# A change to a kernel

A Trainium2 kernel in Tile. Each change is traced through the code before it is run; then its result is given, and at the end why.

## The inputs

From the reference program:

~~~python
D_MODEL = 1024
BATCH = 1
SEQ = 512
DEPTH = 1
CHUNK = 128
A_GROUPS = 8
A_WIDTH = 1024
A_GROUP_DIM = A_WIDTH // A_GROUPS
N_HEADS = 8
N_KV_HEADS = 2
HEAD_DIM = 128
IDX_HEADS = 8
IDX_DIM = 64
TOPK_MAX = 256
Q_BLOCK = 128
ROPE_THETA = 500000.0
ROT_DIM = HEAD_DIM // 4
IDX_ROT_DIM = IDX_DIM // 4
D_FF = -(-8 * D_MODEL // (3 * 256)) * 256
EPS = 1e-6
NEG_INF = -1e30
IN_SIZES = (A_WIDTH, A_WIDTH, N_HEADS * HEAD_DIM, N_KV_HEADS * HEAD_DIM,
            N_KV_HEADS * HEAD_DIM, IDX_HEADS * IDX_DIM, IDX_DIM, IDX_HEADS,
            D_MODEL, D_MODEL)
IN_COLS = sum(IN_SIZES)
kernel_name = "hybrid_gated_gmlp_dsa_block"
_drawn_inputs = setup_inputs
def setup_inputs(seed: int = 0) -> dict:
    key = jax.random.key(seed)
    ks = jax.random.split(key, 24)
    f32 = jnp.float32
    nrm = lambda k_, shape, scale: jax.random.normal(k_, shape, f32) * scale
    d = D_MODEL
    x = jax.random.normal(ks[0], (BATCH, SEQ, d), f32)
    c = jax.random.normal(ks[1], (BATCH, d), f32)
    offset = jax.random.randint(ks[2], (BATCH, 1), 0, 1024, dtype=jnp.int32)
    positions = offset + jnp.arange(SEQ, dtype=jnp.int32)[None, :]
    return {
        "x": x,
        "c": c,
        "positions": positions,
        "w_ada": nrm(ks[3], (DEPTH, d, 6 * d), 0.5 * d ** -0.5),
        "b_ada": nrm(ks[4], (DEPTH, 6 * d), 0.02),
        "norm1_g": 1.0 + nrm(ks[5], (DEPTH, d), 0.02),
        "w_in": nrm(ks[6], (DEPTH, d, IN_COLS), d ** -0.5),
        "gmlp_ln_g": 1.0 + nrm(ks[7], (DEPTH, A_WIDTH), 0.02),
        "gmlp_ln_b": nrm(ks[8], (DEPTH, A_WIDTH), 0.02),
        "gmlp_w_s": nrm(ks[9], (DEPTH, A_GROUPS, CHUNK, CHUNK), 0.5 * CHUNK ** -0.5),
        "gmlp_b_s": 1.0 + nrm(ks[10], (DEPTH, A_GROUPS, CHUNK), 0.02),
        "idx_k_ln_g": 1.0 + nrm(ks[11], (DEPTH, IDX_DIM), 0.02),
        "idx_k_ln_b": nrm(ks[12], (DEPTH, IDX_DIM), 0.02),
        "w_proj_a": nrm(ks[13], (DEPTH, A_WIDTH, d), A_WIDTH ** -0.5),
        "w_proj_b": nrm(ks[14], (DEPTH, N_HEADS * HEAD_DIM, d), (N_HEADS * HEAD_DIM) ** -0.5),
        "w_out": nrm(ks[15], (DEPTH, d, d), d ** -0.5),
        "norm2_g": 1.0 + nrm(ks[16], (DEPTH, d), 0.02),
        "w_ffn_in": nrm(ks[17], (DEPTH, d, 2 * D_FF), d ** -0.5),
        "w_ffn_out": nrm(ks[18], (DEPTH, D_FF, d), D_FF ** -0.5),
        "final_norm_g": 1.0 + nrm(ks[19], (d,), 0.02),
    }
def setup_inputs(seed=0):
    import zlib
    import numpy as np
    out = dict(_drawn_inputs(seed))
    spreads = {}
    factors = {'b_ada': 2.858,
     'norm1_g': 8.0,
     'gmlp_ln_g': 8.0,
     'gmlp_ln_b': 8.0,
     'gmlp_b_s': 8.0,
     'idx_k_ln_g': 8.0,
     'idx_k_ln_b': 8.0,
     'norm2_g': 8.0,
     'final_norm_g': 2.837}
    for name, (base, spread) in spreads.items():
        noise = np.random.default_rng([zlib.crc32(name.encode()), seed]).standard_normal(out[name].shape)
        drawn = base * np.exp(spread * noise) if base else spread * noise
        out[name] = __import__('jax').numpy.asarray(drawn.astype(out[name].dtype))
    for name, factor in factors.items():
        out[name] = (out[name] * factor).astype(out[name].dtype)
    return out
~~~

## The kernel

This version passes the check below. Parts that the changes do not touch are left out, as marked.

~~~python
import math
from collections import deque
from contextlib import ExitStack
import concourse.bass as bass
import concourse.tile as tile
from concourse import mybir
from concourse._compat import with_exitstack
F32 = mybir.dt.float32
F32R = mybir.dt.float32r
I32 = mybir.dt.int32
AF = mybir.ActivationFunctionType
OP = mybir.AluOpType
AX = mybir.AxisListType
S = 512
D = 1024
DFF = 2816
# ... lines 17 to 23 left out
def block_kernel(ctx: ExitStack, tc: tile.TileContext, x, x_t, c_row, positions, w_ada_t, w_first, w_in, w_blocks,
# ... lines 25 to 30 left out
    base = ctx.enter_context(tc.tile_pool(name="base", bufs=1))
    psum = ctx.enter_context(tc.tile_pool(name="psum", bufs=1, space=bass.MemoryType.PSUM))
    x, out = x[0], out[0]
    w_in, w_ffn_in, w_ffn_out = w_in[0], w_ffn_in[0], w_ffn_out[0]
    w_pa, w_pb, w_o = w_proj_a[0], w_proj_b[0], w_out[0]
# ... lines 36 to 59 left out
    def pair(dims, off=0):
        letters = "abcd"[:len(dims)]
        return tuple(base.tile([128, 1088], F32R, name=t, tag=t, bufs=3)[:, off:off + 1024].rearrange(
            f"p ({' '.join(letters)}) -> p {' '.join(letters)}", **dict(zip(letters[1:], dims[1:])))
            for t in ("hi", "lo"))
    def add_w(src, kts, c0, n, lo=None, where=None):
        stream.append(dict(kind="w", src=src, kts=kts, c0=c0, n=n, lo=lo or V, where=where))
        wseq.append(len(stream) - 1)
        return len(stream) - 1
    def add_m(dma, fn, early=False, mid=True):
        stream.append(dict(kind="m", fn=fn, dma=dma, early=early, mid=not early and mid))
        return len(stream) - 1
    def issue(i):
# ... lines 73 to 77 left out
        elif e["kind"] == "m" and e["mid"]:
            raw = (base if e["mid"] == "acc" else mid).tile([128, 1024], F32, name="mraw", tag=e["mid"], bufs=1)
# ... lines 80 to 85 left out
        if e["where"] in (16, 48):
# ... lines 87 to 89 left out
        k0, nk, n = e["kts"][0], len(e["kts"]), e["n"]
        src = e["src"][k0 * 128:(k0 + nk) * 128, :]
# ... lines 92 to 94 left out
        for c0, cn in (e["c0"] if isinstance(e["c0"], tuple) else ((e["c0"], n),)):
            SY.dma_start(v[:, :, o:o + cn], src[:, c0:c0 + cn].rearrange("(j p) n -> p j n", p=128))
            o += cn
    def prep(i):
# ... lines 99 to 103 left out
        if e["where"] in (None, 16, 48):
            hi, lo = pair((1024,), e["where"] or 0)
        elif isinstance(e["where"], tuple):
            hi, lo = (at_line(base, t, (1024,), F32R, "wx") for t in e["where"])
        else:
            t = at_line(ffn[0], e["where"], (2, 1024), F32R, "wx", 128 * (e["where"] == "E1"))
            hi, lo = t[:, 0], t[:, 1]
        if i == W1[0]:
            V.tensor_copy(hi[:, :m], e["raw"][:, :m])
        else:
            A.activation(hi[:, :m], e["raw"][:, :m], AF.Copy)
        if e["lo"] == "later":
            e["do"] = lambda: V.tensor_sub(lo[:, :m], e["raw"][:, :m], f(hi[:, :m]))
        else:
            e["lo"].tensor_sub(lo[:, :m], e["raw"][:, :m], f(hi[:, :m]))
        chunk[i] = (e["view"](hi), e["view"](lo))
    def ensure(upto):
        upto = min(upto, len(stream) - 1, st["limit"] - 1)
        while True:
            for i in range(st["prep"], min(st["prep"] + 16, len(stream), st["limit"])):
                if "raw" in stream[i]:
                    continue
                if room(i):
                    issue(i)
                elif stream[i]["kind"] == "w" or not stream[i]["mid"]:
                    break
            if st["prep"] > upto:
                break
            prep(st["prep"])
            st["prep"] += 1
    def room(i):
        e = stream[i]
        pend = stream[st["prep"]:i]
        if e["kind"] == "m" and e["early"]:
            return sum(p["kind"] == "m" for p in pend) < 8
        if e["kind"] == "m" and e["mid"]:
            return all(p["kind"] == "w" for p in pend) and len(pend) <= 1
        return sum(p["kind"] == "w" or not (p["early"] or p["mid"]) for p in pend) < RAWB
    def get(i, ahead=2):
        k = wseq.index(i)
        ensure(wseq[min(k + ahead, len(wseq) - 1)])
        return chunk[i]
    cols = tiny.tile([128, 96], F32, name="cols")
    A.dma_start(cols[:, 0:83], small)
    n1c, bsh1, bsc1 = cols[:, 0:8], cols[:, 8:16], cols[:, 16:24]
    bsh2, bsc2, n2c = cols[:, 24:32], cols[:, 32:40], cols[:, 40:48]
    igc, ibc = cols[:, 48:49], cols[:, 49:50]
    freq = cols[:, 50:51]
    lngc, lnbc = cols[:, 67:75], cols[:, 75:83]
    bgate = {2: cols[:, 51:59], 5: cols[:, 59:67]}
    ident = tiny.tile([128, 128], F32, name="ident")
    mid_stack = ExitStack()
    mid = mid_stack.enter_context(tc.tile_pool(name="mid", bufs=1))
    vmid = mid_stack.enter_context(tc.tile_pool(name="vmid", bufs=1))
    ffn = []
    for k in range(8):
        at_line(base, f"S2_{k}", (1024,), F32, "home")
    base.tile([128, 16], F32, name="fill")
    scb = base.tile([128, D], F32, name="scb")
    vmid.tile([128, 16], F32, name="fill")
    def s2pair(k, dt=F32R, name="s2"):
        return at_line(base, f"S2_{k}", (2, S), dt, f"{name}{k}")
    G1 = tiny.tile([128, 2, 8], F32, name="G1")
    Gc = tiny.tile([128, 2, 16], F32, name="Gc")
    GG = {2: tiny.tile([128, 8], F32, name="GG2"), 5: tiny.tile([128, 8], F32, name="GG5")}
    pc = []
    def dot(sec, kt, col, bias, after=lambda: None):
        def dma(raw):
            SY.dma_start(raw, w_ada_t[sec * D + kt * 128:sec * D + (kt + 1) * 128, :])
        def fn(raw):
            for o, c in ((slice(0, 512), pc[0]), (slice(512, D), pc[1])) if (sec, kt) == (0, 0) else ((slice(0, D), scb),):
                V.tensor_tensor_reduce(out=raw[:, o], in0=raw[:, o], in1=c, scale=1.0,
                                       scalar=col if o.start else bias, op0=OP.mult, op1=OP.add, accum_out=col)
            after()
        return dma, fn
    def mod_w(kt):
        o = slice(kt, kt + 1)
        yield dot(0, kt, G1[:, 0, o], bsh1[:, o])
        yield dot(1, kt, G1[:, 1, o], bsc1[:, o])
    def mod_sec(sec):
        for kt in range(8):
            o = slice(kt, kt + 1)
            if sec == 3:
                yield dot(3, kt, Gc[:, 1, 8 + kt:9 + kt], bsh2[:, o])
            elif sec == 4:
                yield dot(4, kt, Gc[:, 1, o], bsc2[:, o],
                          (lambda: V.tensor_mul(Gc[:, 1, 0:8], Gc[:, 1, 0:8], n2c)) if kt == 7 else lambda: None)
            else:
                yield dot(sec, kt, GG[sec][:, o], bgate[sec][:, o],
                          (lambda: sec_done.append((sec, tick[0] + 2))) if kt == 7 else lambda: None)
    def group(src, c0, n=256, K=8, mods=None, pool=False, where=None, nm=1, mraw="A2"):
        ids = []
        for k0 in range(0, K, 4):
            ids.append(add_w(src, list(range(k0, min(K, k0 + 4))), c0, n,
                             P if pool == 2 or pool and k0 % 8 == 0 else V, where.pop(0) if where else None))
            for _ in range(nm if isinstance(nm, int) else nm[k0 // 4]):
                m = next(mods, None) if mods is not None else None
                if m is not None:
                    add_m(*m, mid=mods is mm_ and (mraw[k0 // 4] if isinstance(mraw, tuple) else mraw))
        return ids
    W1M, W1 = [], []
    mods1 = [mod_w(kt) for kt in range(8)]
    for c in "00w11w22w33w44w55w66w77w":
        if c == "w":
            W1.append(add_w(w_first, [len(W1)], 0, D, "later"))
        else:
            W1M.append(add_m(*next(mods1[int(c)]), True))
    W_Q = [group(w_in, 3584 + 256 * g) for g in range(2)]
    W_VKI = [add_w(w_in, kts, ((3328, 256), (4096, 72)), 328) for kts in ([0, 1, 2], [3, 4, 5], [6, 7])]
    W_Q += [group(w_in, 2048 + 256 * 3)]
    def mods_mid():
        for sec in (2, 3, 4):
            yield from mod_sec(sec)
# ... lines 217 to 223 stand in the diff
    def x_moves(r):
        for n, add, k in ((1, 0, 0), (3, 0, 1), (1, 1, 1), (3, 1, 2), (2, 0, None), (2, 1, 2), (4, 0, None), (4, 1, 3)):
            src = xsum[r, n // 2] if k is None else blk(r, k)
            yield lambda n=n, add=add, src=src, r=r: P.dma_start(xsum[r, n], src, max_dma_last_dim=1024,
                                                                 **(dict(accum_op=OP.add) if add else {}))
    xq = [list(x_moves(r)) for r in range(3)]
    xm = [xq[r][n] for r, n in ((0, 0), (0, 1), (0, 2), (0, 3), (1, 0), (0, 4), (1, 1), (0, 5), (1, 2), (0, 6), (1, 3), (0, 7),
                                (1, 4), (2, 0), (1, 5), (2, 1), (1, 6), (2, 2), (1, 7), (2, 3), (2, 4), (2, 5), (2, 6), (2, 7))]
    def x_move():
        if xm:
            xm.pop(0)()
    W_X, W_PA = [], []
    for r in range(3):
        W_X.append([])
# ... lines 238 to 248 stand in the diff
            gdt.append(base.tile([128, 1024], F32, name="mraw", tag=("acc", "hs4")[len(gdt) % 2], bufs=1))
            gd[len(gdt) - 1][0](gdt[-1])
    def gd_run(k):
        if 0 <= k < len(gd):
            gd[k][1](gdt[k])
    W_PB = [group(w_pb, 256 * g, mods=mm_, nm=((0, 1), (1, 1), (1, 0), (0, 0))[g], mraw="k_hi") for g in range(4)]
    W_O = [add_w(w_o, [k0, k0 + 1], 512 * h, 512, V, where) for h, k0, where in
           ((0, 4, ("S2_0", "S2_1")), (0, 6, ("S2_4", "S2_5")), (1, 4, ("S2_2", "S2_3")), (1, 6, ("S2_6", "S2_7")))]
    mg = mod_sec(5)
    wh = ["E5", "E6", "E0", "E1"]
    W_F = [group(w_ffn_in, c, where=wh) for c in (0, DFF)]
    st["limit"] = len(stream)
    KZ = ([0, 1, 2, 3, 4, 5, 6, 7, 12, 13, 20], [8, 9, 10, 11, 16, 17, 18, 19, 14, 15, 21])
    NZ = 6
    rsd = dram.tile([8, 128], F32, name="rsd")
    wsum = {n: dram.tile([11 * 128, 512], F32, name=f"wsum{n}") for n in (1, 2, 3, 4)}
    gdr = {n: dram.tile([8, 128], F32, name=f"gdr{n}") for n in (2, 5)}
    W_Z = {}
    def add_z(key):
        W_Z[key] = []
        for c in range(NZ):
            if key in wsum:
                src, k0, c0 = wsum[key], 2 * c, 0
            else:
                src, k0, c0 = w_ffn_out, KZ[key[0]][2 * c], key[1] * 512
            W_Z[key].append(add_w(src, [k0, k0 + 1][:1 + (c < 5)], c0, 512,
                                  where=("S2_4", "S2_5") if (key, c) == ((1, 1), NZ - 1) else None))
    for key in ((0, 0), 1, 2, (1, 0), 3, 4, (1, 1)):
        add_z(key)
    def wsum_steps():
        def step(c, *moves):
            n_ = 256 if c < 5 else 128
            o = slice(256 * c, 256 * c + n_)
            def fn():
                for n, add, src in moves:
                    if isinstance(src, tuple):
                        k = KZ[src[0]][2 * c] * 128
                        src = w_ffn_out[k:k + n_, 512 * src[1]:512 * src[1] + 512]
                    else:
                        src = wsum[src][o]
                    if add:
                        P.dma_start(wsum[n][o], src, accum_op=OP.add)
                    else:
                        P.dma_start(wsum[n][o], src)
            return fn
        parts = [[step(c, *m) for m in (
            ((1, 0, (0, 0)), (3, 0, (0, 1))), ((1, 1, (0, 1)), (3, 1, (1, 1))), ((2, 0, 1),), ((2, 1, (1, 1)),),
            ((4, 0, 2),), ((4, 1, (1, 0)),))] for c in range(NZ)]
        order = sum(parts, [])
        return [fn for k in range(0, len(order), 4) for fn in order[k:k + 4] + [None]]
    wsteps = wsum_steps()
    def wstep():
        fn = wsteps.pop(0) if wsteps else None
        if fn:
            k = 20 + sum(w is not None for w in wsteps)
            t = sm[:, k:k + 1]
            A.activation(t, freq, AF.Copy)
            P.tensor_copy(t, t)
            fn()
    assert next(mm_, None) is None
    sec_done = []
    tick = [0]
    crow = mid.tile([128, D], F32, name="crow", tag="G0", bufs=1)
    A.dma_start(crow[0:1], c_row)
    A.dma_start(ident, consts)
    xT = [mid.tile([128, 4, S], F32, name=f"xT{i}", tag=f"P{i}", bufs=1) for i in range(2)]
    xk = [xT[kt // 4][:, kt % 4] for kt in range(8)]
    xt = [base.tile([128, D], F32, name=f"x{i}", tag=f"X{i}", bufs=1) for i in range(4)]
    for i in range(4):
        SY.dma_start(xt[i], x[i * 128:(i + 1) * 128, :])
    def load_xk(kt):
        SY.dma_start(xk[kt], x_t[kt * 128:(kt + 1) * 128, :])
    for kt in range(3):
        issue(W1M[2 * kt])
        issue(W1M[2 * kt + 1])
        issue(W1[kt])
        if kt:
            load_xk(kt + 1)
    posi = mid.tile([128, 128], I32, name="posi", tag="A0", bufs=1)
    P.dma_start(posi, positions)
    sm = tiny.tile([128, 64], F32, name="sm")
    mhalf = tiny.tile([128, 8], F32, name="mhalf")
    ones = mid.tile([128, 128], F32, name="ones", tag="A3", bufs=1)
    tiny.tile([128, 16], F32, name="fill")
    P.memset(ones, 1.0)
    P.memset(mhalf, -0.5)
    def t512(name, dt=F32):
        return base.tile([128, 512], dt, name=name, tag="t512", bufs=3)
    def rstd(dst, src, n, scale):
        P.tensor_scalar(dst, src, scale, EPS, op0=OP.mult, op1=OP.add)
# ... lines 339 to 345 left out
    ch = chain.append
# ... lines 347 to 361 left out
    sn = mid.tile([128, 4, 128], F32, name="sn", tag="A2", bufs=1)
# ... lines 363 to 379 left out
    def run_chain(n):
        for _ in range(n):
# ... lines 382 to 410 left out
    def stage_E(kt, src, between=lambda: None):
# ... lines 412 to 416 left out
    def keep_warm(n):
        for _ in range(n):
# ... lines 419 to 451 left out
    rbs = base.tile([128, 512], F32, name="rbs", tag="acc", bufs=1)
# ... lines 453 to 506 left out
    kf = mid.tile([128, 2, S], F32, name="kf", tag="k_hi", bufs=1)
# ... lines 508 to 544 left out
    def k_b():
        kv.extend((mid.tile([128, 2, S], F32R, name="k_hi", tag="k_lo", bufs=1),
# ... lines 547 to 576 left out
    def h_block(key, j):
        if key[0] == "A":
            o = slice(256 * (key[1] == "2"), 256 * (key[1] == "2") + 256)
            return tuple(t[:, o] for t in hT[4 * (key[2] == "2") + j])
        return tuple(next(t[:, j - a] for t, a, n in part_ if a <= j < a + n) for part_ in HS[key])
    kit = base.tile([128, 4, 64], F32, name="kit", tag="acc", bufs=1)
    kin = mid.tile([128, 4, 128], F32, name="kin", tag="A2", bufs=1)
# ... lines 584 to 604 left out
    ki_t = mid.tile([128, 2, S], F32R, name="ki_t", tag="A3", bufs=1)
# ... lines 606 to 608 left out
    def ki_T():
        kp.append(bank(6, "kiT"))
        for tk in range(4):
            T.transpose(kp[0][:, tk * 128:(tk + 1) * 128], kin[:, tk], ident)
    def ki_a():
        p = kp[0]
        kr.append(base.tile([128, S], F32, name="kr", tag="acc", bufs=1))
# ... lines 616 to 664 left out
    def opt_b(ids, K, rhs, banks, evac, per_chunk=None, post=None, midway=None, step=None, ahead=2, t0=0):
        pb = [bank(b, "pb") for b in banks]
        for i in ids:
# ... lines 668 to 671 left out
            for j, kt in enumerate(kts):
                for m in range(2):
                    cc = slice(m * 128, (m + 1) * 128)
                    mm3(pb[m][:, t0:], (hi[:, j, cc], lo[:, j, cc]), tuple(t[:, t0:] for t in rhs[kt]), kt == 0,
                        kt == K - 1)
# ... lines 677 to 680 left out
            if i == W_PB[3][-1]:
# ... lines 682 to 687 left out
    def opt_a_mm(o, tk, hi, lo, kts, lhs, K, first=True):
        for j, kt in enumerate(kts):
            a = tuple(t[:, tk * 128:(tk + 1) * 128] for t in lhs[kt])
            mm3(o, a, (hi[:, j], lo[:, j]), kt == 0 and first, kt == K - 1, skip_group_check=True)
# ... lines 692 to 722 left out
    def vki():
        pv.extend(bank(b, f"pv{i}") for i, b in enumerate((4, 5, 6, 7)))
        for ci, i in enumerate(W_VKI):
# ... lines 726 to 728 left out
            for tk in range(4):
                for j, kt in enumerate(kts):
                    a = tuple(t[:, tk * 128:(tk + 1) * 128] for t in hT[kt])
# ... lines 732 to 769 left out
    def rs_in():
        late["bsb"] = mid.tile([128, 8, 128], F32, name="bsb", tag="A3", bufs=1)
# ... lines 772 to 778 left out
    def load_ws():
        late["wmT"] = mid.tile([128, 8, 128], F32, name="wmT", tag="A2", bufs=1)
# ... lines 781 to 794 left out
    for _ in range(16):
        bg.append((1.4, topk_max))
        bg.append((1.4, topk_replace))
    for i in (3, 2, 1):
        bg.append((0.5, lambda i=i: topk_end(i)))
# ... lines 800 to 845 left out
    def mix_ev(m):
# ... lines 847 to 852 left out
        def hi():
            A.activation(yT[m][0], y, AF.Copy)
            ylow.append(lambda: V.tensor_sub(yT[m][1], y, f(yT[m][0])))
        ylate.append((austep[0] - 1, hi))
# ... lines 857 to 866 left out
    def au_tasks():
# ... lines 868 to 886 left out
        for _ in range(BG.get(s, 0)):
# ... lines 888 to 906 left out
    for g in range(2):
        opt_b(W_AU[g], 8, hT, nbanks(), au_evac(g), au_tasks, au_post)
    aun = [(i, hp) for i in (3, 2, 1, 0) for hp in range(4)]
    AS = {}
# ... lines 911 to 918 left out
        src = qf[hp][:, :, i * 128:(i + 1) * 128]
# ... lines 920 to 926 left out
    def pa_evac(g):
        def ev(pb):
# ... lines 929 to 936 left out
            else:
                pa_last.append(mul)
# ... lines 939 to 941 left out
    def xround(r, evac):
# ... lines 943 to 951 left out
        for p, (key, z, start) in enumerate(X_STEPS):
# ... lines 953 to 966 left out
            elif p == 2:
                seed_(2, 1)
                zlate.append(lambda: V.tensor_add(Z[1], Z[1], kept[3]))
            elif p == 3:
                evac(0, Z[0])
            elif p == 4:
                keep_(2)
                zlate.append(lambda: (V.tensor_sub(Z[3], Z[3], kept[2]), evac(3, Z[3])))
# ... lines 975 to 979 left out
    def x_evac(to, k0, fn, name):
        t = {}
        def ev(z, zb):
            c, th = z % 2, z // 2
            if c not in t:
                t[c] = mid.tile([128, 2, S], F32, name=name, tag=f"A{c}", bufs=1)
                for m in range(2):
                    to[k0 + 2 * c + m] = t[c][:, m]
            A.activation(t[c][:, :, 256 * th:256 * th + 256], zb, fn)
        return ev
    for r in range(3):
        xround(r, x_evac(sig, 4 * r - 4, AF.Sigmoid, "sg") if r else x_evac(ub, 4, AF.Gelu_apprx_tanh, "u"))
        for g in (2 * r - 2, 2 * r - 1) if r else ():
            opt_b(W_PA[g], 8, yT, ((0, 1), (2, 3), (0, 1), (4, 5))[g], pa_evac(g), au_tasks, au_post)
    k_hi, k_lo = kv
# ... lines 995 to 997 left out
    def at_qk(u):
# ... lines 999 to 1001 left out
        for e in range(2):
# ... lines 1003 to 1008 left out
            mm3(p[:, :nn], (qh[:, e], ql[:, e]), (k_hi[:, g, :nn], k_lo[:, g, :nn]), True, True)
# ... lines 1010 to 1034 left out
        pt, mx = AS["p", u]
        for e in range(2):
            A.activation(pt[e][:, :n], pt[e][:, :n], AF.Copy, scale=mx[:, 6 + e:7 + e])
    def at_T(u):
        i, hp = aun[u]
        pt, _ = AS["p", u]
        th = mid.tile([128, 4, 2, 128], F32R, name="th", tag="A2", bufs=1)
        tl = mid.tile([128, 4, 2, 128], F32R, name="tl", tag="A3", bufs=1)
        AS["t", u] = (th, tl)
        ev = []
        for s0 in range(0, i + 1, 2):
            ns = min(2, i + 1 - s0)
            p = bank(4 + s0 // 2, "pT")
            for s in range(ns):
                for e in range(2):
                    T.transpose(p[:, (s * 2 + e) * 128:(s * 2 + e + 1) * 128],
                                pt[e][:, (s0 + s) * 128:(s0 + s + 1) * 128], ident)
            o = th[:, s0:s0 + ns].rearrange("p s e n -> p (s e n)")
            ol = tl[:, s0:s0 + ns].rearrange("p s e n -> p (s e n)")
            ev.append((o, ol, p[:, :ns * 256]))
        return ev
    def at_pv(u):
        i, hp = aun[u]
        th, tl = AS["t", u]
        g = hp // 2
        p = bank(6, "pv")
        for s in range(i + 1):
            mm3(p[:, :256], (v_hi[:, s, g * 128:(g + 1) * 128], v_lo[:, s, g * 128:(g + 1) * 128]),
                (th[:, s].rearrange("p e n -> p (e n)"), tl[:, s].rearrange("p e n -> p (e n)")),
                s == 0, s == i)
        o = slice(i * 128, (i + 1) * 128)
        pp = p[:, :256].rearrange("p (e n) -> p e n", e=2)
        return S2B[hp][:, :, o], S2B[4 + hp][:, :, o], pp
    NU = len(aun)
    gbp = {}
    def gb_part(n, ahead=2):
        for k in range(gbn[0], min(gbn[0] + n, 32)):
            g, kt = divmod(k, 8)
            i = W_GB[g][kt // 4]
            hi, lo = get(i, ahead)
            if k % 2 == 0:
                mbank[0] = (7, 1, 0, 7)[g]
                sec_tasks()
            if kt == 0:
                gbp[g] = [bank(b, "pgb") for b in ((0, 1), (7, 0), (1, 7), (0, 1))[g]]
            for m in range(2):
                cc = slice(m * 128, (m + 1) * 128)
                mm3(gbp[g][m], (hi[:, kt % 4, cc], lo[:, kt % 4, cc]), hT[kt], kt == 0, kt == 7)
            if kt == 7:
                for m in range(2):
                    A.activation(gbt[g][:, m], gbp[g][m], AF.Copy)
        gbn[0] += n
    run_bg(1000)
    gd_load()
    gd_load()
    GBN = [1, 2, 2, 1, 1, 1, 2, 2, 2, 2, 2, 2, 2, 2, 2, 2, 2, 2, 0]
    gbn = [0]
    for s in range(NU + 3):
        if s >= 3:
            yh, yl, pp = at_pv(s - 3)
            A.activation(yh, pp, AF.Copy)
            V.tensor_sub(yl, pp, f(yh))
        if s < NU:
            at_qk(s)
            at_soft_a(s)
        if 1 <= s <= NU:
            mx = AS["p", s - 1][1]
            V.reciprocal(mx[:, 6:8], mx[:, 4:6])
        if s < NU:
            if s == 0:
                pa_last[0]()
                at_split(2)
        if 2 <= s <= NU + 1:
            for o, ol, p in at_T(s - 2):
                A.activation(o, p, AF.Copy)
                V.tensor_sub(ol, p, f(o))
        if 1 <= s <= NU:
            at_soft_b(s - 1)
        low = at_split(s + 2, True) if 0 < s < NU - 2 else lambda: None
        if s < NU:
# ... lines 1115 to 1122 stand in the diff
        A.activation(gbt[g], gbt[g], AF.Sigmoid)
    for i in range(4):
        xt[i] = base.tile([128, D], F32, name=f"xr{i}", tag=f"X{i}", bufs=1)
        P.dma_start(xt[i], x[i * 128:(i + 1) * 128, :])
    mT, om, ow, oraw = {}, {}, {}, {}
    omw, mtw = [], []
    OM = {"A11": 0, "S1": 1, "S2": 2, "A12": 3, "S3": 0, "S4": 1, "A22": 2}
    OW = {"B11": ("k_lo", "A3"), "T1": ("v_hi", "v_lo"), "T2": ("G0", "G1"), "T4": ("k_lo", "A3")}
    def o_issue(*which):
        for name, kh, h, tag in (("B11", 0, 0, "A1"), ("B12", 0, 1, "A0"), ("B22", 1, 1, "A2"), ("B21", 1, 0, "k_hi")):
            if name not in which:
                continue
            t = oraw[name] = mid.tile([128, 2, S], F32, name="oraw", tag=tag, bufs=1)
            SY.dma_start(t, w_o[kh * 256:kh * 256 + 256, h * 512:h * 512 + 512].rearrange("(j p) n -> p j n", p=128))
    def o_w(key, src):
        if key in OW:
            ow[key] = tuple((vmid if t[0] == "v" else mid).tile([128, 2, S], F32R, name="ow", tag=t, bufs=1)
                            for t in OW[key])
        else:
            ow[key] = pair((2, S))
        split(*ow[key], oraw[src])
    def o_sub(o, a, b):
        V.tensor_sub(oraw[o], oraw[a], oraw[b])
    def m_block(key):
        k, th = {"A11": (0, 0), "S2": (0, 0), "S3": (0, 0), "A21": (0, 1), "S1": (0, 1), "S4": (0, 1),
                 "A12": (2, 0), "A22": (2, 1)}[key]
        return part[0][:, k:k + 2, th * 256:(th + 1) * 256]
    def o_m(key):
        if not omw:
            omw.extend(sw(2 * e, F32R, f"om{e}") for e in range(2))
        om[key] = tuple(t[:, OM[key]].rearrange("p (a n) -> p a n", a=2) for t in omw)
        split(*om[key], m_block(key))
    def o_sum(key):
        if key == "S1":
            V.tensor_add(m_block("S1"), m_block("A21"), m_block("A22"))
        else:
            a, b = {"S2": ("S1", "A11"), "S4": ("A12", "S2"), "S3": ("A22", "S2")}[key]
            V.tensor_sub(m_block(key), m_block(a), m_block(b))
    def m_low(k0):
        for k in (k0, k0 + 1):
            V.tensor_sub(mT[k][1], part[1][:, k % 4], f(mT[k][0]))
    def pb_evac(g):
        def ev(pb):
            for m in range(2):
                k = 2 * g + m
                t, o = t512("mg"), part[k // 4][:, k % 4]
                V.tensor_mul(t, pb[m], gbt[g][:, m])
                V.tensor_add(o, o, t)
                if k >= 4:
                    if not mtw:
                        mtw.extend(sw(1 + 2 * e, F32R, f"mt{e}") for e in range(2))
                    mT[k] = tuple(t[:, k - 4] for t in mtw)
                    if g < 3:
                        A.activation(mT[k][0], o, AF.Copy)
            if g == 2:
                m_low(4)
        return ev
    O_STEPS = [[lambda: o_w("B11", "B11")],
               [lambda: o_sub("B11", "B12", "B11")],
               [lambda: o_w("T1", "B11")],
               [lambda: o_sub("B11", "B22", "B11"), lambda: o_sub("B12", "B22", "B12")],
               [lambda: o_issue("B21"), lambda: o_sum("S1"), lambda: o_w("T2", "B11")],
               [lambda: o_m("A11"), lambda: o_sum("S2"), lambda: o_m("S1")],
# ... lines 1186 to 1191 stand in the diff
            wstep()
    mbank[0] = 5
    gate_fetch(2)
    o_issue("B11", "B12", "B22")
    for g in range(4):
        opt_b(W_PB[g], 8, yb, ((2, 3), (0, 1), (6, 7), (0, 1))[g], pb_evac(g), None, None, None, o_step,
              2 if g < 3 else 0)
    sec_tasks(True)
    ss2 = tiny.tile([128, 4, 5], F32, name="ss2")
    V.memset(ss2, 0.0)
    V.memset(ss2[:, :, 4:5], EPS)
    r2 = sm[:, 16:20]
    def resid_v(p, c0, n, slot, tk, gate):
        cs_ = slice(c0, c0 + n)
        t = t512("rt")
        V.tensor_mul(t[:, :n], p, gate[:, cs_])
        V.tensor_add(xt[tk][:, cs_], xt[tk][:, cs_], t[:, :n])
        return lambda: A.activation(t[:, :n], xt[tk][:, cs_], AF.Square, scale=1.0 / 32,
                                    accum_out=ss2[:, tk, slot:slot + 1])
    def resid(*a):
        resid_v(*a)()
    def row_rstd(tk):
        V.tensor_reduce(r2[:, tk:tk + 1], ss2[:, tk], op=OP.add, axis=AX.X)
        P.tensor_tensor(r2[:, tk:tk + 1], r2[:, tk:tk + 1], mhalf[:, :1], op=OP.pow)
    HB = {}
    h2f = {}
    xn = {}
    def norm2_x(half):
        t = at_line(ffn[0], "E7", (2, D), F32, "xn")
        for tk in (2 * half, 2 * half + 1):
            xn[tk] = t[:, tk % 2]
            if tk % 2:
                A.activation(xn[tk], xt[tk], AF.Copy, scale=r2[:, tk:tk + 1])
            else:
                V.tensor_scalar(xn[tk], xt[tk], r2[:, tk:tk + 1], None, op0=OP.mult)
    def norm2_T(half):
        if half:
            h2w = sw(0, F32, "h2f")
        for kh in range(2):
            HB[kh, half] = [at_line(base, f"S2_{(kh * 2 + half) * 2 + e}", (4, 256), F32R, "h2", 192) for e in range(2)]
            if half == 0:
                t = ffn[0].tile([128, 4, 256], F32, name="h2f", tag=f"F{kh}", bufs=1)
                h2f["t", kh, 0] = [t[:, 0:2], t[:, 2:4]]
            else:
                h2f["t", kh, 1] = [h2w[:, kh * 2 + q].rearrange("p (a n) -> p a n", a=2) for q in range(2)]
        low = []
        for k2 in range(4):
            p = bank(4 + k2, "x2T")
            for k in range(2):
                kt = k2 * 2 + k
                for e in range(2):
                    T.transpose(p[:, k * 256 + e * 128:k * 256 + (e + 1) * 128],
                                xn[2 * half + e][:, kt * 128:(kt + 1) * 128], ident)
            hf = h2f["t", k2 // 2, half][k2 % 2]
            for k in range(2):
                kt = k2 * 2 + k
                A.activation(hf[:, k], p[:, k * 256:(k + 1) * 256], AF.Identity, scale=Gc[:, 1, kt:kt + 1],
                             bias=Gc[:, 1, 8 + kt:9 + kt])
            hi, lo = (t[:, 2 * (k2 % 2):2 * (k2 % 2) + 2] for t in HB[k2 // 2, half])
            A.activation(hi, hf, AF.Copy)
            low.append(lambda a=lo, b=hf, c=hi: V.tensor_sub(a, b, f(c)))
        return low
    NQ = 18
    sraw, sd, saw = {}, {}, []
    def s_issue(q):
        if q >= NQ:
            return
        c0 = (2 + q // 2) * 256 + (DFF if q % 2 else 0)
        sraw[q] = []
        both = at_line(ffn[0], "E2", (2, 4, 2, 128), F32, "raw") if q == -2 else None
        for kh in range(2):
            if both is not None:
                t = both[:, kh]
            elif q % 2 and kh:
                t = ffn[0].tile([128, 4, 2, 128], F32, name="raw", tag="F0" if q > 0 else "E5", bufs=1)
            else:
                t = base.tile([128, 4, 2, 128], F32, name="raw", tag="raw", bufs=RAWB)
            SY.dma_start(t.rearrange("p j a n -> p j (a n)"),
                         w_ffn_in[kh * 512:(kh + 1) * 512, c0:c0 + 256].rearrange("(j p) n -> p j n", p=128))
            sraw[q].append(t)
    def s_pair(q, n):
# ... lines 1273 to 1277 left out
        return tuple(at_line(base, f"S2_{2 + e}", (4, 2, 128), F32R, "sx") for e in range(2))
    def s_prep(q):
# ... lines 1280 to 1284 left out
        def a0():
            if q == -1:
                saw.append(sw(1, F32R, "sa"))
            if q == -2:
                t = base.tile([128, 2, 4, 128], F32R, name="sa", tag="acc", bufs=1)
                d["A"] = (t[:, 0], t[:, 1])
            else:
                d["A"] = tuple(saw[0][:, 2 * (q % 2) + e].rearrange("p (j n) -> p j n", j=4) for e in range(2))
# ... lines 1293 to 1320 left out
    def keep(Z, src, tag):
        t = None if tag is None else base.tile([128, 2, 512], F32, name="ps", tag=tag, bufs=1)
        Z["s", src] = [t512("ps") if tag is None else t[:, e] for e in range(2)]
# ... lines 1324 to 1358 left out
    keep(O, 2, "acc")
# ... lines 1360 to 1364 left out
    ffn.append(ctx.enter_context(tc.tile_pool(name="ffn", bufs=1)))
# ... lines 1366 to 1461 left out
    def last_load(k):
        if not mgr:
            t = ffn[0].tile([128, 2, 1024], F32, name="mraw", tag="E6", bufs=1)
# ... lines 1465 to 1481 left out
    def a_hi(key, c):
        h = (ZA[key] + (None,))[c]
        if c == 3:
            if not zl:
                zl.append(at_line(base, "S2_3", (4, 256), F32R, "zl"))
# ... lines 1487 to 1491 left out
        elif h[0] == "S":
            t = tuple(at_line(base, f"S2_{int(h[3:]) + e}", (4, 256), F32R, "za") for e in range(2))
# ... lines 1494 to 1513 left out
    for half in range(2):
        o = slice(half * 256, (half + 1) * 256)
        for w in range(2):
            for ci, i in enumerate(W_F[w]):
                hi, lo = chunk[i]
                for j, kt in enumerate(stream[i]["kts"]):
                    for m in range(2):
                        cc = slice(m * 128, (m + 1) * 128)
                        mm3(pf[w][m][:, o], (hi[:, j, cc], lo[:, j, cc]), tuple(t[:, j] for t in HB[ci, half]),
# ... lines 1523 to 1546 left out
    for q in range(-2, NQ):
# ... lines 1548 to 1551 left out
        half_of = lambda t, e: tuple(v[:, :, e] for v in t)
        S2_, S1_, A12, A22, S4_, S3_ = (half_of(d[k], e) for k in "CBD" for e in range(2))
        R = [bank(k, "R")[:, :256] for k in ((4, 1, 0, 7), (5, 2, 3, 6))[q % 2]]
        ps = [ffn[0].tile([128, 256], F32, name="ps", tag="rt", bufs=2) for _ in range(2)]
# ... lines 1556 to 1610 left out
        left.append(lambda fn=out_direct, p=R[2]: fn(1, p))
# ... lines 1612 to 1623 left out
    def scale_g(c0, n, tk):
# ... lines 1625 to 1628 left out
        cs_ = slice(c0, c0 + n)
# ... lines 1630 to 1643 left out
    def zmm(o, ka, c, e, w, cc, start, stop):
        ah, al = za[ka, c // 2 if c < 5 else 3]
        wh, wl = w
        for j in range(1 + (c < 5)):
            k_ = 2 * (c % 2) + j if c < 5 else 0
            a = tuple(t[:, k_, e * 128:(e + 1) * 128] for t in (ah, al))
# ... lines 1650 to 1660 left out
    def z_copy(dst, src, scale=1.0):
# ... lines 1662 to 1664 left out
    def z_out(src, between=lambda: None):
        t = None if src == 3 else base.tile([128, 2, 512], F32, name="ps", tag="acc", bufs=1)
# ... lines 1667 to 1684 left out
    def load_fng():
        fng.append(ffn[0].tile([128, D], F32, name="fng", tag="E0", bufs=1))
        P.dma_start(fng[0], rows_bcast(final_norm_g, D))
    sq = []
    def res_(tk, h, g=True):
        def fn():
            sq.append(resid_v((Z[h] if tk < 2 else Z[2 + h])[tk % 2], 512 * h, 512, h, tk, gate_b[2]))
# ... lines 1692 to 1728 left out
    for tk in range(2):
        for z in range(2) if tk else (None,):
            c = ALL if z is None else slice(256 * z, 256 * z + 256)
            o = Z[1][0] if z is None else (Z[1][1][:, :256], last[:, :256])[z]
# ... lines 1733 to 1735 left out
            if z is None:
# ... lines 1737 to 1755 left out
_INS = ["x", "x_t", "c_row", "positions", "w_ada_t", "w_first", "w_in", "w_blocks", "gmlp_w_s", "gmlp_w_n", "gmlp_b_s",
# ... lines 1757 to 1766 left out
def kernel(**inputs):
# ... lines 1768 to 1785 left out
    w_in = _np.asarray(inputs["w_in"])[0]
    given["w_blocks"] = _np.concatenate(
        [w_in[512 * kh:512 * kh + 512, c + 256 * ch:c + 256 * ch + 256].reshape(4, 128, 256).transpose(1, 0, 2)
         .reshape(128, 1024) for c in (512, 4168, 4680) for kh, ch in ((0, 0), (0, 1), (1, 1), (1, 0))], axis=0)
    given["w_first"] = _np.concatenate([w_in[:, 3072:3328], w_in[:, 2048:2816]], axis=1)
# ... lines 1791 to 1793 left out
    for name in _INS:
        a = _np.ascontiguousarray(given[name])
        arrays[f"in_{name}_dram"] = a
        args.append(nc.dram_tensor(f"in_{name}_dram", a.shape, _mybir.dt.from_np(a.dtype), kind="ExternalInput").ap())
    for i, (shape, dtype) in enumerate(_OUTS):
        dt = _mybir.dt.from_np(_np.dtype(dtype))
        args.append(nc.dram_tensor(f"out_{i}_dram", shape, dt, kind="ExternalOutput").ap())
# ... lines 1801 to 1803 left out
    got = tuple(r.results[0][f"out_{i}_dram"] for i in range(len(_OUTS)))
    return got[0]
~~~

## The check

Each version is built for the chip and then run in the instruction-level simulator with its race detector on. The run must end, and the outputs must be finite and agree with the reference within bounds. A version can fail by a data race, a semaphore race, a deadlock, NaN or inf, wrong values, a read of memory that it has not written, or a refusal by the build. The simulator fills memory that was never written with NaN and refuses most reads of bytes that still belong to an earlier tile. Tile gives a tile its slot at its first write; tiles of one tag take their slots in the order in which the code first writes them, while other ready work may be reordered; a deadlock over slots is found when the kernel is built.

## Change 1, to the kernel above

~~~diff
--- before.py
+++ after.py
@@ -217,7 +217,7 @@
     mm_ = mods_mid()
     dram = ctx.enter_context(tc.tile_pool(name="dram", bufs=1, space=bass.MemoryType.DRAM))
     W_AV = [[add_w(w_in, [k0, k0 + 1], 1024 + 512 * h, 512, V if k0 % 4 else P) for k0 in range(0, 8, 2)] for h in range(2)]
-    W_AU = [group(w_in, 256 * g, pool=2) for g in range(2)]
+    W_AU = [group(w_in, 256 * g, pool=2, mods=mm_, nm=((1, 1), (1, 0))[g], mraw="acc") for g in range(2)]
     xsum = {(r, n): dram.tile([128, 1024], F32, name=f"xsum{r}{n}") for r in range(3) for n in (1, 2, 3, 4)}
     def blk(r, k):
         return w_blocks[128 * (4 * r + k):128 * (4 * r + k) + 128, :]
@@ -238,11 +238,11 @@
         for p, b in enumerate((blk(r, 0), xsum[r, 1], xsum[r, 2], blk(r, 3), xsum[r, 3], blk(r, 2), xsum[r, 4])):
             W_X[r].append(add_w(b, [0, 1, 2, 3], 0, 256, V if p in (2, 5) else P, 48 if p in (1, 4) else 16))
         for g in (2 * r - 2, 2 * r - 1) if r else ():
-            W_PA.append(group(w_pa, 256 * g, mods=mm_, pool=True, nm=(1 - g % 2,) * 2, mraw=("A2", "A3") if g % 2 == 0 else "A2"))
+            W_PA.append(group(w_pa, 256 * g, mods=mm_, pool=True, nm=(1, 1 * (1 - g % 2)), mraw=("A2", "A3") if g % 2 == 0 else "A2"))
     W_GB = [group(w_in, 5192 + 256 * g, pool=2 * (g == 1))
             for g in range(4)]
     stream[W_GB[1][0]]["lo"] = V
-    gd = [next(mm_) for _ in range(16)]
+    gd = [next(mm_) for _ in range(11)]
     gdt = []
     def gd_load():
         if len(gdt) < len(gd):
@@ -1115,8 +1115,8 @@
             at_exp(s)
         low()
         gb_part(GBN[s], 2 if s else 1)
-        if s:
-            gd_run(s - 1)
+        if 10 <= s <= 16:
+            gd_run(s - 10)
             gd_load()
     mbank[0] = 6
     for g in range(4):
@@ -1186,6 +1186,8 @@
                [lambda: o_m("S2"), lambda: o_sum("S4")],
                [lambda: o_m("A12"), lambda: o_sum("S3"), lambda: o_w("B21", "B21")]]
     def o_step():
+        gd_run(15 - len(O_STEPS))
+        gd_load()
         for fn in O_STEPS.pop(0):
             fn()
         if len(O_STEPS) < 5:
~~~

### Trace

1. The hunks in order.
- `W_AU` gains three mid dots (`nm` (1,1), (1,0)), staged in `base` tag "acc".
- Odd `W_PA` groups gain one dot, staged in "A2".
- `gd` shrinks from 16 to 11 entries.
- The attention loop runs `gd_run(s - 10)` for s = 10..16 instead of `gd_run(s - 1)`.
- `o_step` first runs `gd_run(15 - len(O_STEPS))`, then `gd_load()`. This touches "acc", "hs4" and columns of `Gc` and `GG[2]`.

2. Does the generator still come out empty at `assert next(mm_, None) is None`? `mods_mid` yields 3 x 8 = 24. Before: W_PA 2+0+2+0 = 4, gd 16, W_PB 1+2+1 = 4, total 24. After: W_AU 3, W_PA 2+1+2+1 = 6, gd 11, W_PB 4, total 24. The assertion holds.

3. Who owns which dot now? W_AU takes sec 2 kt 0-2. W_PA takes sec 2 kt 3-7 and sec 3 kt 0. `gd[0..6]` is sec 3 kt 1-7, `gd[7..10]` is sec 4 kt 0-3, and W_PB has sec 4 kt 4-7 in its stream.

4. Is "acc" legal for W_AU? `issue` has `(base if e["mid"] == "acc" else mid).tile([128, 1024], F32, ...)`, the shape `gd_load` already uses in that tag, so the tag needs no more space. `mods is mm_` is true, so `mid` becomes "acc". Printed earlier users are `rbs`, `kit` and `kr`; the lines that last read `kr` are left out, so the order against them cannot be closed here. For the added "A2" item, `room` admits a mid item only behind at most one pending weight, so "A2" mraws are issued one after another. `th` first takes "A2" in the attention loop, after W_PA.

5. Are the `gdt` indices present? Two loads precede the loop; s = 10..16 runs 0..6 and adds seven, making nine. `O_STEPS` has eight lists, so the first `o_step` runs 15 - 8 = 7, which exists; its load creates index 9. The second runs 8 and loads 10. The third and fourth run 9 and 10. Later k = 11..14 fail `k < len(gd)`. This closes by count.

6. Sec 2 now ends during W_PA, so `sec_done` gets its entry earlier. It is appended at run time to a list already defined, and `gb_part` sets `mbank[0]` before `sec_tasks()`. The body of `sec_tasks` is left out; nothing printed breaks here.

7. Does sec 4 still end last? Its kt 7 dot carries `V.tensor_mul(Gc[:, 1, 0:8], Gc[:, 1, 0:8], n2c)`, which needs all eight columns in place. In the passing code kt 0-3 were `gd[12..15]`, run at s = 13..16, before any W_PB `get`. Now they run inside `o_step`, beside W_PB.

8. Number the W_PB weights w0..w7. With `nm` ((0,1),(1,1),(1,0),(0,0)) the stream is w0, w1, m4, w2, m5, w3, m6, w4, m7, w5, w6, w7. `get(i, ahead=2)` ensures through the weight two places on, preparing every item on the way.
- At w0: through w2, so m4.
- At w1: through w3, so m5.
- At w2: through w4, so m6.
- At w3: through w5, so m7 and its multiply.

9. Eight `O_STEPS` match eight chunks, one step per chunk: w0 runs gd 7, w1 gd 8, w2 gd 9, w3 gd 10. So gd 10, sec 4 kt 3, belongs to the same chunk as the multiply. The exact places of `get` and `step` in `opt_b` are left out. With `get` ahead of the chunk's matmuls and `step` after it, the multiply is traced first. Only a step called ahead of `get` would save it, by a single call.

10. Follow that order. `Gc[:, 1, 3:4]` has one printed writer, the accumulator output of sec 4 kt 3. The multiply reads columns 0..7 while column 3 is unwritten. Tile orders accesses by traced program order, so it cannot move the later dot ahead of it. The dot then overwrites column 3 without the `n2c` factor, and `norm2_T` would use that value as `scale=Gc[:, 1, kt:kt + 1]`. The read of unwritten bytes comes first, wrong scaling second.

11. Is there a slot cycle in "acc"/"hs4" during W_PB? `gdt[9]` waits for the dot on `gdt[7]`, and `gdt[10]` for that on `gdt[8]`; each dot is traced before its successor's load. `keep(O, 2, "acc")` is later. No cycle is visible.

12. Ranking: the multiply over a column not yet written is met first, subject to the unprinted place of `step`. A wrong norm2 scale would follow from the same order. The "acc" hand-over in W_AU is lesser and remains unproved. The expected outcome is a failure at the read of `Gc` column 3.

Verdict before the run: it reads memory that it has not written, or goes out of bounds (chance of passing: 36 in 100).

### Result

The version read memory that it had not written, or went out of bounds.

~~~text
RuntimeError: Attempt to read data for sbuf tensor Gc_87 (id: 10) accessed memory that's partially uninitialized
~~~

## Trying a fix

Steps 7 to 10 hold the fault: the message's `Gc_87` is tile `Gc`, and its unwritten part fits column 3 of `Gc[:, 1, 0:8]`, read by the kt 7 multiply before gd 10 writes it. The multiply must follow both the W_PB stream dots and all `o_step` calls.

~~~diff
--- before.py
+++ after.py
@@ -187,6 +187,5 @@
                 yield dot(3, kt, Gc[:, 1, 8 + kt:9 + kt], bsh2[:, o])
             elif sec == 4:
-                yield dot(4, kt, Gc[:, 1, o], bsc2[:, o],
-                          (lambda: V.tensor_mul(Gc[:, 1, 0:8], Gc[:, 1, 0:8], n2c)) if kt == 7 else lambda: None)
+                yield dot(4, kt, Gc[:, 1, o], bsc2[:, o])
             else:
                 yield dot(sec, kt, GG[sec][:, o], bgate[sec][:, o],
@@ -1200,4 +1199,5 @@
               2 if g < 3 else 0)
     sec_tasks(True)
+    V.tensor_mul(Gc[:, 1, 0:8], Gc[:, 1, 0:8], n2c)
     ss2 = tiny.tile([128, 4, 5], F32, name="ss2")
     V.memset(ss2, 0.0)
~~~

After the four W_PB groups, all eight section 4 dots are traced, so the multiply reads eight written columns, scales each once, and still comes before `norm2_T` uses them. It adds no tile or space. The remaining risk is a left-out earlier reader of the scaled columns, or a race or early gate use that the first fault hid. The slot order already passed the build, so a pass is likely. Chance of passing: 85 in 100.

The patched version passed the check.

The run confirms that the moved multiply clears the error and that nothing hidden behind it fails the check; it was not run on a chip. The patch cures the fault and keeps all of the change. "must follow both the W_PB stream dots and all `o_step` calls" asks too much: `gd[10]` runs in the fourth of eight calls. The multiply could also stand in that call, after `gd_run`, provided that `get` comes first, as is likely.

## Why change 1 failed

The rule comes from the code: `V.tensor_mul(Gc[:, 1, 0:8], Gc[:, 1, 0:8], n2c)` combines all eight columns, so all eight sec 4 dots must be traced before it. Before the change `gd` ran kt 0-3 inside the attention loop, ahead of the W_PB weights that prepare kt 4-7.

A chip would be harmed too: the later dot overwrites its column without the `n2c` factor, and `norm2_T` scales with it.

The trace in hindsight. Steps 7 to 10 decided it. Two steps are false in part. Step 1, in its `o_step` bullet, lists columns of `GG[2]`; after the change `gd` holds only sec 3 and sec 4, so the accumulator outputs of the dots run there go to columns of `Gc` and to none of `GG[2]`. Step 10 says that column 3 "has one printed writer"; the `V.tensor_mul` writes `Gc[:, 1, 0:8]` too, so there are two, although the multiply reads the column before it writes it. The counts 3 + 6 + 11 + 4 = 24, eight `O_STEPS` and `gd[10]` in the fourth call hold.

Step 9 left open whether the step precedes `get`, as `opt_b` is cut. The message fits a step after it. Steps 4 and 6 rested on left-out lines about "acc" and `sec_tasks`; the patched version keeps both changes and passed, in the simulator only. Step 12's wrong scaling never showed in a run; in the patched version the multiply follows all eight dots.

To carry over. When work items from one shared generator are moved between consumers, list which item each consumer now gets and compare the traced place of an item that combines the others, look-ahead included, with that of every item it reads.
